# A change to a kernel

A Trainium2 kernel in raw Bass for eight cores. Each change is traced through the code before it is run; then its result is given, and at the end why.

## The inputs

From the reference program:

~~~python
D_MODEL = 1024
BATCH = 4
SEQ = 4096
DEPTH = 1
ATTN_HEADS = 4
ATTN_HEAD_DIM = 64
ATTN_WIDTH = ATTN_HEADS * 2 * ATTN_HEAD_DIM
CONV_WIDTH = D_MODEL // 2
CONV_K = 3
Q_BLOCK = 128
NORM_EPS = 1e-6
LAMBDA_PARAM_STD = 0.1
IN_SPLITS = (
    ATTN_WIDTH,
    ATTN_WIDTH,
    ATTN_WIDTH,
    ATTN_WIDTH,
    CONV_WIDTH,
    CONV_WIDTH,
    CONV_WIDTH,
    CONV_WIDTH,
    D_MODEL,
    D_MODEL,
)
IN_COLS = sum(IN_SPLITS)
kernel_name = "hybrid_diffattn_shortconv_gated_merge"
def setup_inputs(seed: int = 0) -> dict:
    key = jax.random.key(seed)
    ks = jax.random.split(key, 16)
    f32 = jnp.float32
    nrm = lambda k, shape, s: jax.random.normal(k, shape, f32) * s
    return {
        "x": nrm(ks[0], (BATCH, SEQ, D_MODEL), 1.0),
        "w_in": nrm(ks[1], (DEPTH, D_MODEL, IN_COLS), D_MODEL ** -0.5),
        "lambda_q1": nrm(ks[2], (DEPTH, ATTN_HEAD_DIM), LAMBDA_PARAM_STD),
        "lambda_k1": nrm(ks[3], (DEPTH, ATTN_HEAD_DIM), LAMBDA_PARAM_STD),
        "lambda_q2": nrm(ks[4], (DEPTH, ATTN_HEAD_DIM), LAMBDA_PARAM_STD),
        "lambda_k2": nrm(ks[5], (DEPTH, ATTN_HEAD_DIM), LAMBDA_PARAM_STD),
        "subln_gain": 1.0 + nrm(ks[6], (DEPTH, 2 * ATTN_HEAD_DIM), 0.02),
        "conv_w": nrm(ks[7], (DEPTH, CONV_K, CONV_WIDTH), CONV_K ** -0.5),
        "w_attn_o": nrm(ks[8], (DEPTH, ATTN_WIDTH, D_MODEL), ATTN_WIDTH ** -0.5),
        "w_conv_o": nrm(ks[9], (DEPTH, CONV_WIDTH, D_MODEL), CONV_WIDTH ** -0.5),
        "b_merge": nrm(ks[10], (DEPTH, 2 * D_MODEL), 0.01),
        "w_out": nrm(ks[11], (DEPTH, D_MODEL, D_MODEL), D_MODEL ** -0.5),
        "g_pre": 1.0 + nrm(ks[12], (DEPTH, D_MODEL), 0.02),
        "g_post": 1.0 + nrm(ks[13], (DEPTH, D_MODEL), 0.02),
    }
~~~

## The kernel

This version passes the check below. Parts that the changes do not touch are left out, as marked.

~~~python
import contextlib
import math
import ml_dtypes
import numpy as np
import concourse.bass as bass
import concourse.mybir as mybir
from concourse.bass_utils import run_bass_kernel_spmd
F32 = mybir.dt.float32
BF16 = mybir.dt.bfloat16
AF = mybir.ActivationFunctionType
ALU = mybir.AluOpType
D = 1024
KC = 8
NT = 4096
NOWN = 2048
NB = 16
EPS = 1e-6
LAM_INIT = 0.8 - 0.6 * math.exp(-0.3 * 0)
SLOPES = [2.0 ** (-8.0 * (i + 1) / 4) for i in range(4)]
# ... lines 20 to 35 stand in the diff
KQ_QUOTA = 1.0
BLOCKS = []
for t_ in range(4):
# ... lines 39 to 44 stand in the diff
    def diag(dl, place=None):
        return [(4 * s + dl, [(qb, qb if place is None else place) for qb in range(dl, 4)], True)]
# ... lines 47 to 53 left out
GROUPS = [(s, h) for one, two in ((3, 0), (2, 1)) for h in range(4) for s in (one, two)]
S_ORDER = [3, 0, 2, 1]
UNITS = []
for g_, (s_, h_) in enumerate(GROUPS):
# ... lines 58 to 60 left out
NG = len(GROUPS)
# ... lines 62 to 65 left out
    return sum(len(cols) for _, cols, _ in UNITS[n][3])
def exp_calls(p):
    n, kds = PIECES[p]
    _, s, h, segs, _, _ = UNITS[n]
    at = {}
    for j, cols, _ in segs:
        for qb, cb in cols:
            at[cb] = float(SLOPES[h] * 256.0 * (j - (4 * s + qb if h == 0 else 4 * s + 1.5)))
    runs = []
    for cb in sorted(at):
# ... lines 76 to 83 left out
    _, s, h, segs, first, _ = UNITS[n]
    order = []
    for j, cols, dg in segs:
        for k, (qb, cb) in enumerate(cols):
# ... lines 88 to 95 left out
    waiting, more, steps, quota = [], [], [[] for _ in range(NBLK)], 0.0
    for n in range(NBLK):
        kd, i = BLOCKS[n]
# ... lines 99 to 118 left out
KQ_EARLY = [x for step in KQ_STEPS for x in step]
KQ_LATE = late_tiles(KQ_EARLY)
# ... lines 121 to 129 stand in the diff
    lag = {"pe": 0.22, "act": 0.13, "dve": 0.13, "pool": 0.15}
    end = {}
# ... lines 132 to 134 left out
        end[item] = clock[eng] + lag[eng]
# ... lines 136 to 143 left out
    conv = []
    for q in range(16 + CONV_LAG):
        if q < 16:
            conv += ([("halo", q // 4)] if q % 4 == 0 else []) + [("cc", q // 4, q % 4), ("cx", q // 4, q % 4)]
# ... lines 148 to 159 stand in the diff
    vec = []
# ... lines 161 to 170 left out
    def av_of_group(g):
# ... lines 172 to 177 stand in the diff
        if kq:
            w = KQ_RING.get((kq[0][1], kq[0][4]))
# ... lines 180 to 193 left out
    while True:
# ... lines 195 to 198 left out
        now = clock[eng]
# ... lines 200 to 361 left out
        if eng == "dve":
            for item in vec:
                kind = item[0]
                rank = 5
                cost = 0.7
# ... lines 367 to 373 stand in the diff
                        need += [("gate", x[1] - NZ, 3)]
                    if x[0] == "zc" and 4 * x[1] + x[2] >= 2:
# ... lines 376 to 442 left out
            kind = item[0]
            if kind == "out":
                x = sides[item[1]]
# ... lines 446 to 451 stand in the diff
                elif x[0] == "cx":
# ... lines 453 to 464 left out
            elif kind == "copy_v":
                vec += [("lsum", item[1])] + [("comb", item[1], qb) for qb in range(4)]
# ... lines 467 to 474 stand in the diff
            continue
        for item in pool_q:
# ... lines 477 to 492 left out
        item, cost = ready[0][1:]
# ... lines 494 to 502 left out
        self.engine = engine
        self.seen = {}
    def wait_ge(self, sem, value):
        if self.seen.get(id(sem), 0) < value:
            self.seen[id(sem)] = value
            self.engine.wait_ge(sem, value)
def build_program():
    nc = bass.Bass("TRN2", target_bir_lowering=False)
# ... lines 511 to 517 stand in the diff
    lamv = din("lamv", [1, 256])
# ... lines 519 to 525 stand in the diff
    fsc_d = din("fsc", [128, 8])
    fone_d = din("fone", [128, 16], BF16)
# ... lines 528 to 530 left out
    side_at = {x: i for i, x in enumerate(SIDES)}
# ... lines 532 to 535 left out
    for item in order["pe"]:
        if item[0] in ("av", "avm"):
# ... lines 538 to 548 left out
    with contextlib.ExitStack() as st:
        K = 1024
        ARENA_BYTES = 212736
        arena = st.enter_context(nc.sbuf_tensor("arena", [128, ARENA_BYTES // 2], BF16))
        psum = st.enter_context(nc.psum_tensor("psum", [128, 8, 512], F32))
        def reg(off, nbytes, dt):
            assert off + nbytes <= ARENA_BYTES, (off, nbytes)
            a = arena[:, off // 2:(off + nbytes) // 2]
            return a.bitcast(F32) if dt == F32 else a
        def bank(b):
            return psum[:, b, :]
        def bank_bf16(b):
            return psum[:, b, :].bitcast(BF16)
        o = 0
        def take(n):
            nonlocal o
            r = o
            o += (n + 63) // 64 * 64
            return r
        identb = reg(take(256), 256, BF16)
        mask = reg(take(1024), 1024, BF16).rearrange("p (a q) -> p a q", a=4)
        fsc = reg(take(64), 32, F32)
        fone = reg(take(64), 32, BF16)
        gainb = reg(take(512), 512, F32)
        lamt = reg(take(1024), 1024, F32)
        small = reg(take(512), 512, F32)
        cw = reg(take(48), 48, F32)
        bm = reg(take(64), 64, F32)
# ... lines 577 to 589 stand in the diff
        V = reg(v_off, 33280, BF16).rearrange("p (j h e) -> p j h e", j=32, h=4)
        kt_off = take(32 * K)
        KT = [reg(kt_off + h * 8 * K, 8 * K, BF16) for h in range(4)]
        qt_off = take(16 * K)
        QT = [reg(qt_off + h * 4 * K, 4 * K, BF16) for h in range(4)]
        gattnT = reg(qt_off, 16 * K, BF16).rearrange("p (h t) -> p h t", h=4)
        pt_off = take(12 * K)
        oraw_off = take(2 * 2 * K)
        oraw = [reg(oraw_off + i * 2 * K, 2 * K, F32).rearrange("p (q e) -> p q e", q=4) for i in range(2)]
        gat_off = take(2 * K)
        gat = [reg(gat_off + i * K, K, BF16).rearrange("p (q e) -> p q e", q=4) for i in range(2)]
        att_t = reg(take(1024), 1024, F32)
        spare_off = take(4 * K)
# ... lines 603 to 618 stand in the diff
        wz_off = take(8 * K)
# ... lines 620 to 638 left out
        S_EPSD = small[:, 0:1]
# ... lines 640 to 647 left out
        S_LL = [small[:, 48 + 8 * i:56 + 8 * i] for i in range(2)]
# ... lines 649 to 666 stand in the diff
        d_wq = [sem(f"wq_landed{h}") for h in range(4)]
        d_const = sem("consts_landed")
# ... lines 669 to 671 left out
        d_wo = sem("wo_landed")
# ... lines 673 to 688 stand in the diff
        s_kq = sem("keys_stored")
        s_ones = sem("ones_columns_set")
# ... lines 691 to 701 left out
        s_comb = sem("maps_combined")
# ... lines 703 to 709 stand in the diff
        s_tanh = sem("side_tanh")
# ... lines 711 to 730 left out
        H = 16 * NBLK
# ... lines 732 to 746 stand in the diff
            if what == "k":
                c0 = (kd * 4 + t) * 512
# ... lines 749 to 758 left out
        def partner_keys_used(t):
            return max(k for k, x in enumerate(KQ_EARLY) if x[0] == "k" and x[1:3] == (1, t)) + 1
# ... lines 761 to 791 stand in the diff
            engine.dma_start(out=lamt, in_=lamv.partition_broadcast(128)).then_inc(d_const, 16)
# ... lines 793 to 808 stand in the diff
                if n < NB:
                    if n >= NOS:
                        sp.wait_ge(s_oadd, n - NOS + 1)
                    engine.dma_start(out=xres[n % NOS], in_=x_perm[OUT[n] * 128:(OUT[n] + 1) * 128, :]).then_inc(d_xres[n % NOS], 16)
# ... lines 813 to 823 left out
            for b in range(NOS):
                sp.wait_ge(d_out[b], 16 * len(range(b, NB - 1, NOS)))
            sp.wait_ge(d_last[0], 16)
# ... lines 827 to 866 stand in the diff
                else:
# ... lines 868 to 885 stand in the diff
                    for b in range(8 * t + 4 * kd, 8 * t + 4 * kd + 4):
# ... lines 887 to 933 left out
            def side_step(i, k):
# ... lines 935 to 946 left out
                elif x[0] == "z":
                    s, h = GROUPS[x[1]]
                    pe.wait_ge(d_wz, 16)
                    qb = k // 2
                    for kc in range(4 * (k % 2), 4 * (k % 2) + 4):
# ... lines 952 to 957 stand in the diff
                    for kc in range(KC):
                        mm = engine.matmul(bank(bk)[:, 32 * k:32 * k + 32], lhsT=ring[w % NR][:, kc, :], rhs=hTh[:, kc, :],
# ... lines 960 to 983 left out
            for m in range(NM):
# ... lines 985 to 1007 left out
                for br, half in ((0, gattnT), (1, gconvT)):
                    if m >= 2:
                        pe.wait_ge(s_mprod, 2 * (m - 2) + br + 1)
# ... lines 1011 to 1018 stand in the diff
# ... lines 1019 to 1026 left out
            for n in range(NB):
# ... lines 1028 to 1035 left out
                for half in range(2):
                    for j in range(KC):
                        mm = engine.matmul(bank(b0 + half), lhsT=yT[:, j, i * 128:(i + 1) * 128], rhs=wo[:, j, half * 512:(half + 1) * 512],
                                           start=(j == 0), stop=(j == KC - 1))
# ... lines 1040 to 1064 stand in the diff
                    engine.activation(out=S_E2, in_=S_S2, func=AF.Exp).then_inc(s_lamexp, 1)
                for what, kd, t, h in KQ_STEPS[n]:
                    act.wait_ge(s_kqmm, tile + 1)
                    engine.copy(out=kq_dst(what, kd, t, h), in_=bank(4 + tile % 4)).then_inc(s_kq, 1)
# ... lines 1069 to 1129 left out
            i = OUT[n]
# ... lines 1131 to 1191 stand in the diff
                    engine.tensor_scalar(out=cw, in0=cw, scalar1=0.5, scalar2=None, op0=ALU.mult).then_inc(s_scaled, 1)
                    engine.tensor_scalar(out=bm, in0=bm, scalar1=0.5, scalar2=None, op0=ALU.mult).then_inc(s_scaled, 1)
                    ve.wait_ge(s_lamexp, 2)
                    engine.tensor_tensor(out=S_NLAM, in0=S_E2, in1=S_E1, op=ALU.subtract).then_inc(s_lam, 1)
# ... lines 1196 to 1210 left out
            def take_side(i):
                x = SIDES[i]
                bk = SIDE_BANK[i]
# ... lines 1214 to 1219 stand in the diff
                    if g >= NZ:
                        ve.wait_ge(s_gate, 4 * (g - NZ) + 4)
                    engine.scalar_tensor_tensor(out=sz[g % NZ].rearrange("p b n -> p (b n)"), in0=tt[tanh_slot(x)], scalar=1.0, in1=bank(bk),
                                                op0=ALU.add, op1=ALU.mult).then_inc(s_out, 1)
# ... lines 1224 to 1268 left out
                engine.scalar_tensor_tensor(out=gconvT[:, c, S_ORDER[t] * 512:(S_ORDER[t] + 1) * 512], in0=tt[tanh_slot(("zc", c, t))], scalar=1.0, in1=zr[t % 2],
                                            op0=ALU.add, op1=ALU.mult).then_inc(s_cgate, 1)
# ... lines 1271 to 1301 left out
            def head_mean(g):
# ... lines 1303 to 1306 left out
                engine.tensor_scalar(out=S_MS[ob], in0=S_MS[ob], scalar1=1.0 / 128, scalar2=EPS, op0=ALU.mult, op1=ALU.add).then_inc(s_ms, 1)
            def head_gate(g, qb):
                ob = g % 2
# ... lines 1310 to 1316 stand in the diff
                ve.wait_ge(s_out, side_at["z", g] + 1)
                gv = gainb.unsqueeze(1).broadcast_to([128, 4, 128])
                engine.tensor_tensor(out=sz[g % NZ], in0=sz[g % NZ], in1=gv, op=ALU.mult).then_inc(s_zgain, 1)
# ... lines 1320 to 1382 left out
            for half in range(2):
                cols = slice(half * 512, half * 512 + 512)
                engine.scalar_tensor_tensor(out=ostage[b][:, cols], in0=ostage[b][:, cols], scalar=rsf[:, n:n + 1], in1=xres[b][:, cols],
                                            op0=ALU.mult, op1=ALU.add).then_inc(s_tail, 1)
        def gpsimd_program(engine):
# ... lines 1388 to 1407 stand in the diff
                src = w_y[src[1]] if isinstance(src, tuple) else w_chunk[src]
                engine.dma_start(out=ring[w % NR], in_=src.rearrange("p (a b) -> p a b", a=KC)).then_inc(d_ring[w % NR], 16)
# ... lines 1410 to 1434 left out
                        last_tile = [i for i, x in enumerate(SIDES) if x[0] == "kq" and KQ_RING.get((x[1], x[4])) == w - NR][-1]
# ... lines 1436 to 1484 left out
def kernel(x, w_in, lambda_q1, lambda_k1, lambda_q2, lambda_k2, subln_gain, conv_w,
# ... lines 1486 to 1497 left out
    lamv = np.concatenate([f32(lambda_q1)[0], f32(lambda_k1)[0], f32(lambda_q2)[0], f32(lambda_k2)[0]]).reshape(1, 256)
# ... lines 1499 to 1505 stand in the diff
    shared = dict(w_chunk=w_chunk, w_wide=w_wide, w_y=w_y, wo_r=wo_r, lamv=lamv, gsub=gsub, cw=cw, bm=bm, gpre=gpre, gpost=gpost,
                  identb=identb)
    per_r = []
# ... lines 1509 to 1512 left out
        mask = bf(np.concatenate([tri, tri, other, other], axis=1))
# ... lines 1514 to 1519 left out
        per_r.append((mask, f.reshape(128, 8), np.ascontiguousarray(np.stack([hi, lo], axis=3).reshape(128, 16))))
    in_maps = []
    for c in range(8):
        b, r = c // 2, c % 2
        xb = x[b].reshape(32, 128, D)
        x_perm = np.ascontiguousarray(np.concatenate([xb[r::2], xb[1 - r::2]], axis=0).reshape(NT, D))
        x_halo = np.zeros((NB, 2, D), dtype=np.float32)
        for i in range(NB):
# ... lines 1528 to 1534 stand in the diff
    out = np.empty_like(x)
# ... lines 1536 to 1539 left out
~~~

## The check

Each version is built for the chip and then run in the instruction-level simulator with its race detector on. The run must end, and the outputs must be finite and agree with the reference within bounds. A version can fail by a data race, a semaphore race, a deadlock, NaN or inf, wrong values, a read of memory that it has not written, or a refusal by the build. The simulator fills memory that was never written with NaN and refuses most reads of bytes that still belong to an earlier tile. The race detector takes semaphore waits and drains, with what follows from them, as order. Queue order serves between TensorE's matmuls and transposes, except in the row-tile case below; on another engine it does not order a compute instruction's write after an earlier compute instruction's read, whatever the distance. It also counts as data races, when nothing orders them, two engines on one PSUM bank and 32-partition quadrant, reads included; two matmuls from different row tiles of one tiling mode into one bank and quadrant; and two Pool instructions in which different Q7 cores both read or both write the same 16 partitions, the cores being counted from each operand's start partition. A wait on an engine's compute instruction covers its earlier compute instructions. Most reads of SBUF or PSUM bytes last written under another tensor's name are refused, padding included.

## Change 1, to the kernel above

~~~diff
--- before.py
+++ after.py
@@ -20,16 +20,17 @@
 NPT = 4
 NZ = 2
 NR = 6
-NX, NXN = 6, 4
+NX = 10
 NOS = 4
-TURN_FIRST = 4
-LEAD = 4
-DMA_FROM = 10
+FIRST = 4
+VECTOR_SUMS = 2
 PIECE_KDS = ((0,), (1,))
 Z_AHEAD = 0
 PACE = 0.05
 BACKLOG = 3.5
 AHEAD_MAX = 0.5
+AHEAD = 6
+SQUARE_AHEAD = 8
 CONV_LAG = 1
 TAP_RANK = 5
 JOIN_LEAD = 0.35
@@ -39,6 +40,9 @@
     BLOCKS += [(0, 4 * t_ + d_) for d_ in range(4)] + [(1, 4 * t_ + d_) for d_ in range(4)]
 BLOCKS.append((2, 0))
 NBLK = len(BLOCKS)
+STAT = [[0], [1]] + [[n, n + 1] for n in range(2, NBLK - 1, 2)] + [[NBLK - 1]]
+STAT_OF = {n: k for k, blocks in enumerate(STAT) for n in blocks}
+NSTAT = len(STAT)
 def group_units(s):
     def full(j):
         return [(j, [(qb, qb) for qb in range(4)], False)]
@@ -121,9 +125,9 @@
 KQ_RING = {("k", 2): 0, ("q", 2): 1, ("k", 3): 2, ("q", 3): 3}
 CONV_W = 4
 MERGE_W = 20
-SIDE_STEPS = {"kq": 8, "z": 8, "halo": 2, "cc": 8, "cx": 8, "cb": 8, "zc": 8}
-SIDE_MM = {"kq": 0.2155, "z": 0.228, "halo": 0.22, "cc": 0.2155, "cx": 0.2155, "cb": 0.2155, "zc": 0.2155}
-NSIDE = len(KQ_LATE) + NG + 4 + 4 * 16
+SIDE_STEPS = {"kq": 8, "z": 8, "tr": 1, "halo": 2, "cc": 8, "cx": 8, "cb": 8, "zc": 8}
+SIDE_MM = {"kq": 0.2155, "z": 0.228, "tr": 0.24, "halo": 0.22, "cc": 0.2155, "cx": 0.2155, "cb": 0.2155, "zc": 0.2155}
+NSIDE = len(KQ_LATE) + NG + NG - 1 + 4 + 4 * 16
 def deal():
     order = {"pe": [], "act": [], "dve": [], "pool": []}
     clock = {"pe": 0.0, "act": 0.0, "dve": 0.0, "pool": 0.0}
@@ -148,12 +152,12 @@
         if q >= CONV_LAG:
             conv += [("cb", (q - CONV_LAG) // 4, (q - CONV_LAG) % 4), ("zc", (q - CONV_LAG) // 4, (q - CONV_LAG) % 4)]
     kq = [("kq", *x) for x in KQ_LATE]
-    nx = {"qk": 0, "av": 0, "exp": 0, "z": 0, "mask": 0, "comb": 0, "w": 0, "conv": 0}
+    nx = {"qk": 0, "av": 0, "exp": 0, "z": 0, "tr": 0, "mask": 0, "comb": 0, "w": 0, "conv": 0}
     avm = []
     cur = None
     bank_free = {7: 0.0}
     banks = []
-    total_side = sum(SIDE_STEPS[x[0]] * SIDE_MM[x[0]] for x in kq + conv) + NG * 1.83
+    total_side = sum(SIDE_STEPS[x[0]] * SIDE_MM[x[0]] for x in kq + conv) + NG * 2.07
     total_att = sum(ncols(n) for n in range(NU))
     side_time = 0.0
     att_done = 0
@@ -172,6 +176,9 @@
         return av_of_unit([n for n in range(NU) if UNITS[n][0] == g][-1])
     def side_pick(now):
         g = UNITS[min(PIECES[min(nx["qk"], len(PIECES) - 1)][0], NU - 1)][0]
+        g_ = nx["tr"]
+        if g_ < NG - 1 and ("gate", g_, 3) in end and end["gate", g_, 3] <= now:
+            return ("tr", g_)
         z = nx["z"]
         if z < NG and (z <= g + Z_AHEAD) and (z < NZ or ("gate", z - NZ, 3) in end) and now >= end["wz"]:
             return ("z", z)
@@ -367,7 +374,7 @@
                 if kind == "out":
                     x = sides[item[1]]
                     need = [("full", item[1])]
-                    cost = {"halo": 0.42}.get(x[0], 0.69)
+                    cost = {"halo": 0.42, "tr": 0.36}.get(x[0], 0.69)
                     if x[0] in ("z", "zc"):
                         need.append(("tanh", item[1]))
                     if x[0] == "z" and x[1] >= NZ:
@@ -446,6 +453,8 @@
                 bank_free[banks[item[1]]] = end[item]
                 if x[0] == "kq":
                     end[("sideout", *x)] = end[item]
+                elif x[0] == "tr":
+                    end["turned", x[1]] = end[item]
                 elif x[0] == "z":
                     end["z_in", x[1]] = end[item]
                     vec.append(("zgain", x[1]))
@@ -467,8 +476,6 @@
                 vec += [("sq", item[1], qb) for qb in range(4)] + [("ms", item[1])]
             elif kind == "comb":
                 nx["comb"] += 1
-            elif kind == "gate" and item[2] == 3:
-                end["turned", item[1]] = end[item] + 4.5
             elif kind == "ms":
                 pool_q.append(("rs", item[1]))
                 vec += [("gate", item[1], qb) for qb in range(4)]
@@ -511,7 +518,8 @@
     def din(name, shape, dt=F32):
         return nc.dram_tensor(name, list(shape), dt, kind="ExternalInput").ap()
     x_perm = din("x_perm", [NT, D])
-    x_halo = din("x_halo", [32, D])
+    x_turn = din("x_turn", [32, 128, KC * 128])
+    x_halo = din("x_halo", [128, KC * 32])
     w_chunk = din("w_chunk", [48, 128, KC * 128])
     w_wide = din("w_wide", [2, 128, KC * 512])
     wo_r = din("wo_r", [128, 8 * D])
@@ -519,7 +527,7 @@
     gsub = din("gsub", [1, 128])
     cw_d = din("cw", [128, 12])
     bm_d = din("bm", [128, 16])
-    gpre_d = din("gpre", [1, D])
+    gpre_d = din("gpre", [128, KC])
     gpost_d = din("gpost", [1, D])
     identb_d = din("identb", [128, 128], BF16)
     mask_d = din("mask", [128, 512], BF16)
@@ -577,13 +585,14 @@
         stats = reg(take(1024), 1024, F32)
         hpair = reg(take(128), 128, F32).rearrange("p (b n) -> p b n", b=NB)
         hcc = reg(take(128), 128, F32)
+        gcol = reg(take(64), 32, F32)
+        onesb = reg(take(256), 256, BF16)
         g_off = take(4 * K)
-        gpre = reg(g_off, 4 * K, F32)
         gpost = reg(g_off, 4 * K, F32)
         raw = reg(g_off, 4160, F32).rearrange("p (m q e) -> p m q e", m=2, q=4)
-        assert g_off + 4160 <= 9 * K
-        assert o <= 9 * K, o
-        o = 9 * K
+        assert g_off + 4160 <= 9 * K + 512
+        assert o <= 9 * K + 512, o
+        o = 9 * K + 512
         hTo = reg(take(32 * K), 32 * K, BF16).rearrange("p (a b) -> p a b", a=KC)
         hTh = reg(take(512), 512, BF16).rearrange("p (a b) -> p a b", a=KC)
         v_off = take(33280)
@@ -603,16 +612,19 @@
         PT = [reg(a, 4 * K, BF16).rearrange("p (a q) -> p a q", a=4) for a in (pt_off, pt_off + 4 * K, pt_off + 8 * K, spare_off)[:NPT]]
         late_ring = [take(2 * K), take(2 * K)]
         r0 = o
-        x_off = [take(4 * K) for _ in range(4)] + [spare_off, pt_off + 8 * K]
-        xring = [reg(a, 4 * K, F32) for a in x_off]
-        xn_off = [take(2 * K) for _ in range(2)] + [pt_off, pt_off + 2 * K]
-        xn = [reg(a, 2 * K, BF16) for a in xn_off]
-        junk = reg(pt_off + 4 * K, 2 * K, BF16)
+        take(20 * K)
         hTp = [reg(take(8 * K), 8 * K, BF16).rearrange("p (a b) -> p a b", a=KC) for _ in range(2)]
         wk = [reg(take(2 * K), 2 * K, BF16).rearrange("p (a b) -> p a b", a=KC) for _ in range(4)]
-        wq = [reg(take(2 * K), 2 * K, BF16).rearrange("p (a b) -> p a b", a=KC) for _ in range(4)]
-        wv = [reg(a, 2 * K, BF16).rearrange("p (a b) -> p a b", a=2) for a in late_ring + [oraw_off, gat_off]]
-        grow = reg(kt_off, 4 * K, F32)
+        wq = [reg(take(2 * K), 2 * K, BF16).rearrange("p (a b) -> p a b", a=KC) for _ in range(2)]
+        wv = [reg(take(2 * K), 2 * K, BF16).rearrange("p (a b) -> p a b", a=2) for _ in range(4)]
+        xr = reg(pt_off, 40 * K, F32).rearrange("p (n a b) -> p n a b", n=NX, a=KC)
+        assert pt_off + 40 * K <= r0 + 13 * K
+        squares = [reg(qt_off + (2 + i) * 4 * K, 4 * K, F32) for i in range(2)]
+        sums = [reg(r0 + (13 + i) * K, K, F32) for i in range(2)]
+        roots = [reg(r0 + (15 + i) * K, K, F32) for i in range(2)]
+        rms = [reg(r0 + (17 + i) * K, K, F32) for i in range(2)]
+        sum_hi, sum_lo = [reg(take(512), 512, BF16) for _ in range(2)]
+        lam_t = reg(r0 + 19 * K + 512, 512, F32)
         assert o <= ARENA_BYTES, o
         o = r0
         ring = [reg(a, 2 * K, BF16).rearrange("p (a b) -> p a b", a=KC) for a in [take(2 * K) for _ in range(4)] + late_ring]
@@ -649,18 +661,13 @@
         S_SS = [small[:, 64 + 4 * i:68 + 4 * i] for i in range(2)]
         S_MS = [small[:, 72 + 4 * i:76 + 4 * i] for i in range(2)]
         S_RS = [small[:, 80 + 4 * i:84 + 4 * i] for i in range(2)]
-        ss0 = stats[:, 0:40]
-        sd0 = stats[:, 40:80]
-        rs0 = stats[:, 80:120]
         ssf = stats[:, 120:152]
         sdf = stats[:, 152:168]
         rsf = stats[:, 168:184]
         def sem(name):
             return st.enter_context(nc.semaphore("s_" + name))
         d_x = [sem(f"x_landed{b}") for b in range(NX)]
-        d_turn = [sem(f"block_turned{b}") for b in range(NXN)]
-        d_ident = sem("ident_landed")
-        d_grow = sem("grow_landed")
+        d_gcol = sem("gain_landed")
         d_fsc = sem("fsc_landed")
         d_wv = [sem(f"wv_landed{q}") for q in range(4)]
         d_wk = [sem(f"wk_landed{h}") for h in range(4)]
@@ -673,16 +680,18 @@
         d_xres = [sem(f"xres_landed{b}") for b in range(NOS)]
         d_out = [sem(f"out_stored{b}") for b in range(NOS)]
         d_last = [sem(f"last_stored{b}") for b in range(2)]
-        s_onerow = sem("one_row_set")
         s_eps = sem("eps_set")
-        s_grow = sem("gain_row_spread")
-        s_gpre = sem("gpre_copied")
+        s_onesb = sem("ones_set")
         s_square = sem("block_squared")
-        s_root = sem("block_root")
-        s_recip = sem("block_reciprocal")
-        s_normed = sem("block_normed")
-        s_turned = sem("block_transposed")
-        s_ht = sem("block_stored")
+        s_level = sem("square_sums_halved")
+        s_sum = sem("square_sums")
+        s_vsum = sem("square_sums_by_vector")
+        s_hi = sem("sums_rounded")
+        s_lo = sem("sums_rest")
+        s_sqmm = sem("sums_spread")
+        s_root = sem("sums_root")
+        s_recip = sem("sums_reciprocal")
+        s_normed = sem("columns_normed")
         s_vmm = sem("values_summed")
         s_v = sem("values_stored")
         s_kqmm = sem("keys_summed")
@@ -703,7 +712,6 @@
         s_sq = sem("heads_squared")
         s_ms = sem("head_mean_squares")
         s_rs = sem("head_norms")
-        d_gturn = [sem("gate_turned_%d" % i) for i in range(2)]
         s_gate = sem("heads_gated")
         s_full = sem("side_tile_full")
         s_out = sem("side_tile_taken")
@@ -732,15 +740,16 @@
         n_tanh = len(tanh_tiles)
         def x_source(n):
             kd, i = BLOCKS[n]
-            return x_halo if kd == 2 else x_perm[(kd * 16 + i) * 128:(kd * 16 + i + 1) * 128, :]
-        def by_dma(n):
-            return DMA_FROM <= n < NBLK - 1
-        def stored(n):
-            return sum(1 for k in range(n + 1) if not by_dma(k))
-        def turned(n):
-            return 16 * sum(1 for k in range(n + 1) if by_dma(k) and k % NXN == n % NXN)
-        def rows_of(n):
+            return x_halo if kd == 2 else x_turn[kd * 16 + i]
+        def tokens_of(n):
             return 32 if BLOCKS[n][0] == 2 else 128
+        def normed(n):
+            return KC * (STAT_OF[n] + 1)
+        def wait_sums(queue, n):
+            if n < VECTOR_SUMS:
+                queue.wait_ge(s_vsum, n + 1)
+            else:
+                queue.wait_ge(s_sum, n - VECTOR_SUMS + 1)
         def x_landed(n):
             return 16 * (n // NX + 1)
         def kq_dst(what, kd, t, h):
@@ -761,31 +770,19 @@
         def sync_program(engine):
             sp = Once(engine)
             def x_load(n):
-                if n >= NBLK:
-                    return
                 if n >= NX:
-                    sp.wait_ge(s_normed, n - NX + 1)
-                engine.dma_start(out=xring[n % NX][0:rows_of(n), :], in_=x_source(n)).then_inc(d_x[n % NX], 16)
-            def turn_block(n):
-                if not by_dma(n):
-                    return
-                kd, i = BLOCKS[n]
-                sp.wait_ge(s_normed, n + 1)
-                if kd == 1 and i >= 8:
-                    sp.wait_ge(s_kqmm, partner_keys_used(i // 4 - 2))
-                    sp.wait_ge(s_vmm, 8 * (i // 4 - 2) + 8)
-                dst = hTo[:, :, i * 128:(i + 1) * 128] if kd == 0 else hTp[(i // 4) % 2][:, :, (i % 4) * 128:(i % 4 + 1) * 128]
-                engine.dma_start_transpose(out=dst, in_=xn[n % NXN]).then_inc(d_turn[n % NXN], 16)
+                    sp.wait_ge(s_normed, normed(n - NX))
+                w = KC * tokens_of(n)
+                engine.dma_start(out=xr[:, n % NX, :, :].rearrange("p a b -> p (a b)")[:, 0:w], in_=x_source(n)).then_inc(d_x[n % NX], 16)
             x_load(0)
-            engine.dma_start(out=identb, in_=identb_d).then_inc(d_ident, 16)
-            engine.dma_start(out=grow[0:1, :], in_=gpre_d).then_inc(d_grow, 16)
+            engine.dma_start(out=gcol, in_=gpre_d).then_inc(d_gcol, 16)
             engine.dma_start(out=fsc, in_=fsc_d).then_inc(d_fsc, 16)
             x_load(1)
+            x_load(2)
             sp.wait_ge(d_wv[0], 16)
-            x_load(2)
+            x_load(3)
             sp.wait_ge(d_wv[2], 16)
-            x_load(3)
-            for n in range(4, 13):
+            for n in range(4, NX):
                 x_load(n)
             engine.dma_start(out=fone, in_=fone_d).then_inc(d_const, 16)
             engine.dma_start(out=mask, in_=mask_d.rearrange("p (a q) -> p a q", a=4)).then_inc(d_const, 16)
@@ -793,16 +790,9 @@
             engine.dma_start(out=cw, in_=cw_d).then_inc(d_const, 16)
             engine.dma_start(out=bm, in_=bm_d).then_inc(d_const, 16)
             engine.dma_start(out=gainb, in_=gsub.partition_broadcast(128)).then_inc(d_const, 16)
-            for n in range(13, NBLK):
-                turn_block(n - NX)
+            engine.dma_start(out=identb, in_=identb_d).then_inc(d_const, 16)
+            for n in range(NX, NBLK):
                 x_load(n)
-            for n in range(NBLK - NX, NBLK):
-                turn_block(n)
-            for g in range(NG - 1):
-                s, h = GROUPS[g]
-                sp.wait_ge(s_gate, 4 * g + 4)
-                engine.dma_start_transpose(out=gattnT[:, h, s * 512:(s + 1) * 512].rearrange("p (a q) -> p a q", a=4),
-                                           in_=gat[g % 2].rearrange("p q e -> p (q e)")).then_inc(d_gturn[g % 2], 16)
             sp.wait_ge(s_comb, 4 * NG)
             engine.dma_start(out=gpost, in_=gpost_d.partition_broadcast(128)).then_inc(d_gpost, 16)
             def residual(n):
@@ -827,40 +817,32 @@
             sp.wait_ge(d_last[1], 16)
         def tensor_program(engine):
             pe = Once(engine)
-            pe.wait_ge(s_onerow, 1)
-            pe.wait_ge(d_grow, 16)
-            for half in range(2):
-                engine.matmul(bank(6 + half), lhsT=att_t[0:1, 0:128], rhs=grow[0:1, half * 512:(half + 1) * 512],
-                              start=True, stop=True).then_inc(s_grow, 1)
+            def sums_spread(k):
+                if k >= NSTAT:
+                    return
+                w = sum(tokens_of(n) for n in STAT[k])
+                pe.wait_ge(s_onesb, 1)
+                pe.wait_ge(s_hi, k + 1)
+                pe.wait_ge(s_lo, k + 1)
+                if k >= 2:
+                    pe.wait_ge(s_root, k - 1)
+                engine.matmul(bank(k % 2)[:, 0:w], lhsT=onesb, rhs=sum_hi[:, 0:w], start=True, stop=False)
+                engine.matmul(bank(k % 2)[:, 0:w], lhsT=onesb, rhs=sum_lo[:, 0:w], start=False, stop=True).then_inc(s_sqmm, 1)
             def block_ready(n):
-                if by_dma(n):
-                    pe.wait_ge(d_turn[n % NXN], turned(n))
-                else:
-                    pe.wait_ge(s_ht, stored(n))
-            def transposes(n):
-                if n >= NBLK or by_dma(n):
-                    return
-                rows, nb, bk = rows_of(n), n % NXN, stored(n) % 2
-                pe.wait_ge(d_ident, 16)
-                pe.wait_ge(s_normed, n + 1)
-                if stored(n) > 2:
-                    pe.wait_ge(s_ht, stored(n) - 2)
-                for kc in range(KC):
-                    mm = engine.transpose(bank_bf16(bk)[:, kc * 128:kc * 128 + rows], xn[nb][0:rows, kc * 128:(kc + 1) * 128],
-                                          identb[0:rows, 0:rows])
-                mm.then_inc(s_turned, 1)
-            def values(n):
+                pe.wait_ge(s_normed, normed(n))
+            def value_bank(n):
+                return 2 + n if n < FIRST else 2 + n % 2
+            def values(n, steps=range(KC)):
                 kd, i = BLOCKS[n]
                 block_ready(n)
-                if n >= 2:
+                if n >= FIRST:
                     pe.wait_ge(s_v, n - 1)
-                for kc in range(KC):
-                    if n == 0 and kc == 6:
-                        transposes(1)
+                for kc in steps:
                     pe.wait_ge(d_wv[kc // 2], 16)
                     h = hTo[:, kc, i * 128:(i + 1) * 128] if kd == 0 else hTp[(i // 4) % 2][:, kc, (i % 4) * 128:(i % 4 + 1) * 128]
-                    mm = engine.matmul(bank(2 + n % 2), lhsT=h, rhs=wv[kc // 2][:, kc % 2, :], start=(kc == 0), stop=(kc == KC - 1))
-                mm.then_inc(s_vmm, 1)
+                    mm = engine.matmul(bank(value_bank(n)), lhsT=h, rhs=wv[kc // 2][:, kc % 2, :], start=(kc == 0), stop=(kc == KC - 1))
+                if kc == KC - 1:
+                    mm.then_inc(s_vmm, 1)
             def kq_step(what, kd, t, h, bk, kc):
                 if (what, h) in KQ_RING and (what, kd, t, h) in KQ_LATE:
                     w = ring[KQ_RING[what, h]]
@@ -868,18 +850,19 @@
                     w = wk[h] if what == "k" else wq[h]
                 rhs = hTo[:, kc, t * 512:(t + 1) * 512] if kd == 0 else hTp[t % 2][:, kc, :]
                 return engine.matmul(bank(bk), lhsT=w[:, kc, :], rhs=rhs, start=(kc == 0), stop=(kc == KC - 1))
-            transposes(0)
+            sums_spread(0)
+            sums_spread(1)
             tile = 0
+            spread = 2
             for n in range(NBLK):
-                if n >= TURN_FIRST:
-                    transposes(n + 1)
                 if BLOCKS[n][0] != 2:
                     values(n)
-                if 0 < n < TURN_FIRST:
-                    transposes(n + 1)
+                while spread < NSTAT and STAT[spread][0] <= n + AHEAD:
+                    sums_spread(spread)
+                    spread += 1
                 for what, kd, t, h in KQ_STEPS[n]:
-                    if tile == 0:
-                        pe.wait_ge(s_gpre, 2)
+                    if tile < 4:
+                        pe.wait_ge(s_v, FIRST)
                     if tile >= 4:
                         pe.wait_ge(s_kq, tile - 3)
                     pe.wait_ge((d_wk if what == "k" else d_wq)[h], 16)
@@ -952,6 +935,12 @@
                         i0 = (4 * s + qb) * 128
                         mm = engine.matmul(bank(bk)[:, qb * 128:(qb + 1) * 128], lhsT=hTo[:, kc, i0:i0 + 128], rhs=wz[:, kc, h * 128:(h + 1) * 128],
                                            start=(qb == 0 and kc == 0), stop=(kc == KC - 1), skip_group_check=True)
+                elif x[0] == "tr":
+                    g = x[1]
+                    pe.wait_ge(d_const, 112)
+                    pe.wait_ge(s_gate, 4 * g + 4)
+                    for qb in range(4):
+                        mm = engine.transpose(bank_bf16(bk)[:, qb * 128:(qb + 1) * 128], gat[g % 2][:, qb, :], identb)
                 elif x[0] == "halo":
                     w = CONV_W + 4 * x[1] + k
                     pe.wait_ge(d_ring[w % NR], ring_landed(w))
@@ -1011,8 +1000,7 @@
                     if m < 4:
                         if br == 0:
                             last = max(g for g in range(NG - 1) if GROUPS[g][0] == t)
-                            for b in range(2):
-                                pe.wait_ge(d_gturn[b], 16 * len(range(b, last + 1, 2)))
+                            pe.wait_ge(s_out, side_at["tr", last] + 1)
                             if m == LAST_TURN:
                                 pe.wait_ge(s_lasttaken, 1)
                         else:
@@ -1040,25 +1028,48 @@
                     mm.then_inc(s_omm, 1)
         def scalar_program(engine):
             act = Once(engine)
-            def statistics(n):
+            def square(n):
                 if n >= NBLK:
                     return
-                rows, b = rows_of(n), n % NX
-                act.wait_ge(d_x[b], x_landed(n))
-                engine.activation(out=junk[0:rows, :], in_=xring[b][0:rows, :], func=AF.Square,
-                                  accum_out=ss0[0:rows, n:n + 1]).then_inc(s_square, 1)
-                act.wait_ge(s_square, n + 1)
+                w = KC * tokens_of(n)
+                act.wait_ge(d_x[n % NX], x_landed(n))
+                if n >= 2:
+                    wait_sums(act, n - 2)
+                engine.activation(out=squares[n % 2][:, 0:w], in_=xr[:, n % NX, :, :].rearrange("p a b -> p (a b)")[:, 0:w],
+                                  func=AF.Square).then_inc(s_square, 1)
+            def round_sums(k):
+                if k >= NSTAT:
+                    return
+                w = sum(tokens_of(n) for n in STAT[k])
+                wait_sums(act, STAT[k][-1])
+                if k:
+                    act.wait_ge(s_sqmm, k)
+                engine.copy(out=sum_hi[:, 0:w], in_=sums[k % 2][:, 0:w]).then_inc(s_hi, 1)
+            def root(k):
+                if k >= NSTAT:
+                    return
+                w = sum(tokens_of(n) for n in STAT[k])
                 act.wait_ge(s_eps, 1)
-                engine.activation(out=sd0[0:rows, n:n + 1], in_=ss0[0:rows, n:n + 1], func=AF.Sqrt, bias=S_EPSD[0:rows, :],
-                                  scale=1.0 / D).then_inc(s_root, 1)
-            for n in range(3):
-                statistics(n)
+                act.wait_ge(s_sqmm, k + 1)
+                if k >= 2:
+                    act.wait_ge(s_recip, k - 1)
+                engine.activation(out=roots[k % 2][:, 0:w], in_=bank(k % 2)[:, 0:w], func=AF.Sqrt, bias=S_EPSD, scale=1.0 / D).then_inc(s_root, 1)
+            square(0)
+            round_sums(0)
+            square(1)
+            root(0)
+            round_sums(1)
+            root(1)
+            squared, rounded, rooted = 2, 2, 2
             tile = 0
             for n in range(NBLK):
-                if n <= LEAD:
-                    statistics(n + 3)
-                if n >= LEAD:
-                    statistics(n + 4)
+                while squared < NBLK and squared <= n + SQUARE_AHEAD:
+                    square(squared)
+                    squared += 1
+                while rounded < NSTAT and STAT[rounded][0] <= n + AHEAD:
+                    round_sums(rounded)
+                    root(rounded)
+                    rounded += 1
                 if n == NBLK - 4:
                     act.wait_ge(s_lamsum, 2)
                     engine.activation(out=S_E1, in_=S_S1, func=AF.Exp).then_inc(s_lamexp, 1)
@@ -1131,61 +1142,72 @@
             engine.dma_start(out=out_own[i * 128:(i + 1) * 128, 512:1024], in_=ostage[n % NOS][:, 512:1024]).then_inc(d_last[1], 16)
         def vector_program(engine):
             ve = Once(engine)
-            engine.memset(att_t[0:1, 0:128], 1.0).then_inc(s_onerow, 1)
-            for half in range(2):
-                ve.wait_ge(s_grow, half + 1)
-                engine.tensor_copy(out=gpre[:, half * 512:(half + 1) * 512], in_=bank(6 + half)).then_inc(s_gpre, 1)
-            def norm(n):
-                if n >= NBLK:
+            def sum_squares(n):
+                ve.wait_ge(s_square, n + 1)
+                engine.tensor_reduce(out=sums[STAT_OF[n] % 2][:, 0:128], in_=squares[n % 2].rearrange("p (a b) -> p b a", a=KC),
+                                     axis=mybir.AxisListType.X, op=ALU.add).then_inc(s_vsum, 1)
+            def rest_of_sums(k):
+                if k >= NSTAT:
                     return
-                rows, b, nb = rows_of(n), n % NX, n % NXN
-                ve.wait_ge(s_root, n + 1)
-                engine.reciprocal(out=rs0[0:rows, n:n + 1], in_=sd0[0:rows, n:n + 1]).then_inc(s_recip, 1)
-                ve.wait_ge(s_recip, n + 1)
-                ve.wait_ge(s_gpre, 2)
-                if n >= NXN and by_dma(n - NXN):
-                    ve.wait_ge(d_turn[nb], turned(n - NXN))
-                elif n >= NXN:
-                    ve.wait_ge(s_turned, stored(n - NXN))
-                engine.scalar_tensor_tensor(out=xn[nb][0:rows, :], in0=xring[b][0:rows, :], scalar=rs0[0:rows, n:n + 1],
-                                            in1=gpre[0:rows, :], op0=ALU.mult, op1=ALU.mult).then_inc(s_normed, 1)
-            def store_block(n):
-                if n >= NBLK or by_dma(n):
+                w = sum(tokens_of(n) for n in STAT[k])
+                ve.wait_ge(s_hi, k + 1)
+                if k:
+                    ve.wait_ge(s_sqmm, k)
+                engine.tensor_tensor(out=sum_lo[:, 0:w], in0=sums[k % 2][:, 0:w], in1=sum_hi[:, 0:w], op=ALU.subtract).then_inc(s_lo, 1)
+            def norm(k):
+                if k >= NSTAT:
                     return
-                kd, i = BLOCKS[n]
-                if kd == 0:
-                    dst = hTo[:, :, i * 128:(i + 1) * 128]
-                elif kd == 1:
-                    dst = hTp[(i // 4) % 2][:, :, (i % 4) * 128:(i % 4 + 1) * 128]
-                    if i >= 8:
-                        ve.wait_ge(s_kqmm, partner_keys_used(i // 4 - 2))
-                        ve.wait_ge(s_vmm, 8 * (i // 4 - 2) + 8)
-                else:
-                    dst = hTh
-                ve.wait_ge(s_turned, stored(n))
-                engine.tensor_copy(out=dst, in_=bank_bf16(stored(n) % 2).rearrange("p (a b) -> p a b", a=KC)[:, :, 0:rows_of(n)]).then_inc(s_ht, 1)
+                w = sum(tokens_of(n) for n in STAT[k])
+                nt, n0 = tokens_of(STAT[k][0]), STAT[k][0]
+                kd, i = BLOCKS[n0]
+                ve.wait_ge(s_root, k + 1)
+                engine.reciprocal(out=rms[k % 2][:, 0:w], in_=roots[k % 2][:, 0:w]).then_inc(s_recip, 1)
+                ve.wait_ge(s_recip, k + 1)
+                ve.wait_ge(d_gcol, 16)
+                if kd == 1 and i >= 8:
+                    ve.wait_ge(s_kqmm, partner_keys_used(i // 4 - 2))
+                    ve.wait_ge(s_vmm, 8 * (i // 4 - 2) + 8)
+                for kc in range(KC):
+                    if kd == 0:
+                        dst = hTo[:, kc, i * 128:i * 128 + w]
+                    elif kd == 1:
+                        dst = hTp[(i // 4) % 2][:, kc, (i % 4) * 128:(i % 4) * 128 + w]
+                    else:
+                        dst = hTh[:, kc, :]
+                    if kd == 2:
+                        src = xr[:, n0 % NX, :, :].rearrange("p a b -> p (a b)")[:, kc * 32:kc * 32 + 32]
+                    else:
+                        src = xr[:, n0 % NX:n0 % NX + len(STAT[k]), kc, :]
+                        dst = dst.rearrange("p (a b) -> p a b", b=128)
+                    in1 = rms[k % 2][:, 0:w] if kd == 2 else rms[k % 2][:, 0:w].rearrange("p (a b) -> p a b", b=128)
+                    engine.scalar_tensor_tensor(out=dst, in0=src, scalar=gcol[:, kc:kc + 1], in1=in1, op0=ALU.mult,
+                                                op1=ALU.mult).then_inc(s_normed, 1)
             def store_values(n):
                 kd, i = BLOCKS[n]
                 ve.wait_ge(d_fsc, 16)
                 ve.wait_ge(s_vmm, n + 1)
                 fb = fsc[:, kd * 4:kd * 4 + 4].unsqueeze(2).broadcast_to([128, 4, 128])
-                engine.tensor_tensor(out=V[:, kd * 16 + i, :, 0:128], in0=bank(2 + n % 2).rearrange("p (h e) -> p h e", h=4), in1=fb,
+                engine.tensor_tensor(out=V[:, kd * 16 + i, :, 0:128], in0=bank(2 + n if n < FIRST else 2 + n % 2).rearrange("p (h e) -> p h e", h=4), in1=fb,
                                      op=ALU.mult).then_inc(s_v, 1)
+            sum_squares(0)
+            rest_of_sums(0)
+            sum_squares(1)
             norm(0)
-            store_block(0)
+            rest_of_sums(1)
             norm(1)
+            made = 2
             for n in range(NBLK):
-                store_block(n + 1)
-                if n == LEAD:
-                    norm(n + 2)
+                while made < NSTAT and STAT[made][0] <= n + AHEAD:
+                    rest_of_sums(made)
+                    norm(made)
+                    made += 1
                 if BLOCKS[n][0] != 2:
                     store_values(n)
-                norm(n + 2 if n < LEAD else n + 3)
                 if n == NBLK - 4:
-                    ve.wait_ge(d_const, 96)
-                    engine.scalar_tensor_tensor(out=att_t[:, 0:64], in0=lamt[:, 0:64], scalar=1.0, in1=lamt[:, 64:128],
+                    ve.wait_ge(d_const, 112)
+                    engine.scalar_tensor_tensor(out=lam_t[:, 0:64], in0=lamt[:, 0:64], scalar=1.0, in1=lamt[:, 64:128],
                                                 op0=ALU.mult, op1=ALU.mult, accum_out=S_S1).then_inc(s_lamsum, 1)
-                    engine.scalar_tensor_tensor(out=att_t[:, 64:128], in0=lamt[:, 128:192], scalar=1.0, in1=lamt[:, 192:256],
+                    engine.scalar_tensor_tensor(out=lam_t[:, 64:128], in0=lamt[:, 128:192], scalar=1.0, in1=lamt[:, 192:256],
                                                 op0=ALU.mult, op1=ALU.mult, accum_out=S_S2).then_inc(s_lamsum, 1)
                     engine.tensor_scalar(out=gainb, in0=gainb, scalar1=float(0.5 * (1.0 - LAM_INIT)), scalar2=None,
                                          op0=ALU.mult).then_inc(s_scaled, 1)
@@ -1214,6 +1236,9 @@
                 ve.wait_ge(s_full, i + 1)
                 if x[0] == "kq":
                     engine.tensor_copy(out=kq_dst(*x[1:]), in_=bank(bk)).then_inc(s_out, 1)
+                elif x[0] == "tr":
+                    s, h = GROUPS[x[1]]
+                    engine.tensor_copy(out=gattnT[:, h, s * 512:(s + 1) * 512], in_=bank_bf16(bk)[:, 0:512]).then_inc(s_out, 1)
                 elif x[0] == "z":
                     g = x[1]
                     ve.wait_ge(s_tanh, tanh_rank[i])
@@ -1310,7 +1335,7 @@
                 ve.wait_ge(s_rs, 2 * g + 2)
                 ve.wait_ge(s_zgain, g + 1)
                 if g >= 2:
-                    ve.wait_ge(d_gturn[ob], 16 * (g // 2))
+                    ve.wait_ge(s_out, side_at["tr", g - 2] + 1)
                 engine.scalar_tensor_tensor(out=gat[ob][:, qb, :], in0=oraw[ob][:, qb, :], scalar=S_RS[ob][:, qb:qb + 1],
                                             in1=sz[g % NZ][:, qb, :], op0=ALU.mult, op1=ALU.mult).then_inc(s_gate, 1)
             def z_gain(g):
@@ -1388,20 +1413,40 @@
             po = Once(engine)
             engine.memset(S_EPSD, EPS).then_inc(s_eps, 1)
             engine.memset(S_NEGH, -0.5).then_inc(s_eps, 1)
+            engine.memset(onesb, 1.0).then_inc(s_onesb, 1)
             for q in range(4):
                 engine.dma_start(out=wv[q], in_=w_wide[0][:, q * 1024:(q + 1) * 1024].rearrange("p (a b) -> p a b", a=2)).then_inc(d_wv[q], 16)
-            for h in range(4):
-                po.wait_ge(d_x[2 + h], 16)
+            def halve_squares(n):
+                w = tokens_of(n)
+                sq = squares[n % 2]
+                k = STAT_OF[n]
+                c0 = 128 * (n - STAT[k][0])
+                n0 = n - VECTOR_SUMS
+                po.wait_ge(s_square, n + 1)
+                engine.tensor_tensor(out=sq[:, 0:4 * w], in0=sq[:, 0:4 * w], in1=sq[:, 4 * w:8 * w], op=ALU.add).then_inc(s_level, 1)
+                po.wait_ge(s_level, 2 * n0 + 1)
+                engine.tensor_tensor(out=sq[:, 0:2 * w], in0=sq[:, 0:2 * w], in1=sq[:, 2 * w:4 * w], op=ALU.add).then_inc(s_level, 1)
+                po.wait_ge(s_level, 2 * n0 + 2)
+                if k >= 2:
+                    po.wait_ge(s_lo, k - 1)
+                engine.tensor_tensor(out=sums[k % 2][:, c0:c0 + w], in0=sq[:, 0:w], in1=sq[:, w:2 * w], op=ALU.add).then_inc(s_sum, 1)
+            def key_weight(h):
                 engine.dma_start(out=wk[h], in_=w_chunk[4 + h].rearrange("p (a b) -> p a b", a=KC)).then_inc(d_wk[h], 16)
-            for h in range(2):
-                po.wait_ge(d_x[2 * h], 32)
+            def query_weight(h):
                 engine.dma_start(out=wq[h], in_=w_chunk[h].rearrange("p (a b) -> p a b", a=KC)).then_inc(d_wq[h], 16)
-            po.wait_ge(d_const, 96)
-            for kd in range(2):
-                engine.tensor_copy(out=V[:, kd * 16:kd * 16 + 16, :, 128:130],
-                                   in_=fone[:, kd * 8:kd * 8 + 8].rearrange("p (h e) -> p h e", h=4).unsqueeze(1).broadcast_to(
-                                       [128, 16, 4, 2])).then_inc(s_ones, 1)
-            po.wait_ge(s_normed, NBLK)
+            for n in range(VECTOR_SUMS, NBLK):
+                if 2 <= n < 6:
+                    key_weight(n - 2)
+                elif 6 <= n < 8:
+                    query_weight(n - 6)
+                halve_squares(n)
+                if n == 12:
+                    po.wait_ge(d_const, 112)
+                    for kd in range(2):
+                        engine.tensor_copy(out=V[:, kd * 16:kd * 16 + 16, :, 128:130],
+                                           in_=fone[:, kd * 8:kd * 8 + 8].rearrange("p (h e) -> p h e", h=4).unsqueeze(1).broadcast_to(
+                                               [128, 16, 4, 2])).then_inc(s_ones, 1)
+            po.wait_ge(s_normed, KC * NSTAT)
             engine.dma_start(out=wz, in_=w_wide[1].rearrange("p (a b) -> p a b", a=KC)).then_inc(d_wz, 16)
             def weight(w):
                 src = w_order[w]
@@ -1499,7 +1544,7 @@
     gsub = f32(subln_gain)[0].reshape(1, 128)
     cw = np.ascontiguousarray(f32(conv_w)[0].reshape(3, 4, 128).transpose(2, 1, 0).reshape(128, 12))
     bm = np.ascontiguousarray(f32(b_merge)[0].reshape(16, 128).T)
-    gpre = f32(g_pre)[0].reshape(1, D)
+    gpre = np.ascontiguousarray(f32(g_pre)[0].reshape(KC, 128).T)
     gpost = f32(g_post)[0].reshape(1, D)
     identb = bf(np.eye(128))
     kk = np.arange(128)
@@ -1528,7 +1573,9 @@
             first = 128 * (2 * i + r)
             if first >= 2:
                 x_halo[i] = x[b][first - 2:first]
-        in_maps.append(dict(x_perm=x_perm, x_halo=x_halo.reshape(32, D), mask=per_r[r][0], fsc=per_r[r][1], fone=per_r[r][2],
+        x_turn = np.ascontiguousarray(x_perm.reshape(32, 128, KC, 128).transpose(0, 3, 2, 1).reshape(32, 128, KC * 128))
+        x_halo = np.ascontiguousarray(x_halo.reshape(32, KC, 128).transpose(2, 1, 0).reshape(128, KC * 32))
+        in_maps.append(dict(x_perm=x_perm, x_turn=x_turn, x_halo=x_halo, mask=per_r[r][0], fsc=per_r[r][1], fone=per_r[r][2],
                             **shared))
     nc = _get_program()
     res = run_bass_kernel_spmd(nc, in_maps, core_ids=list(range(8)))
~~~

### Trace

1. The diff, in order.
- Constants: NX=10, FIRST=4, VECTOR_SUMS=2, AHEAD=6, SQUARE_AHEAD=8. STAT groups blocks as [0],[1],[2,3],…,[30,31],[32], so NSTAT=18.
- deal: a new side kind "tr" (one step), and "turned" is now set by its out item.
- Inputs: x_turn, x_halo and gpre arrive with features on partitions.
- Arena: gcol, onesb, a 40 KiB xr, squares in QT[2..3], sums, roots, rms, sum_hi, sum_lo, lam_t; wv moved; wq cut to two.
- Semaphores: s_level, s_sum, s_vsum, s_hi, s_lo, s_sqmm and others are new; d_turn, d_gturn, s_ht are gone.
- Sync: direct loads of xr, and identb joins d_const.
- TensorE: sums_spread into banks 0/1, values in banks 2 to 5 at first, "tr" transposes.
- ScalarE: square, round_sums, root. VectorE: sum_squares, rest_of_sums, norm, the "tr" copy. Pool: onesb, halve_squares, weight loads.
- Host: the layouts.

2. Arena bytes. The small regions up to g_off come to 5184, and raw ends at 9344, under 9728. From 9728: hTo to 42496, hTh 43008, V 76288, KT 109056, QT 125440 (pt_off), PT 137728, oraw 141824, gat 143872, att_t 144896, spare 148992, late_ring 153088 (r0). Then 20 KiB to 173568, hTp 189952, wk 198144, wq 202240, wv 210432, sum_hi/lo 211456. The limit is 212736, so it fits. xr ends at 125440+40960=166400, which equals r0+13K. The sums start there.

3. Shapes. x_turn transposes to (block, feature, KC, token), matching `xr` as (n, a, b). A pair such as n=12,13 uses slots 2 and 3; NX is even, so no pair wraps. Block 32 uses slot 2 with 8*32=256 flat elements, and hTh has 8x32 columns. gcol is [128,8]. The shapes agree.

4. Constants. fone, mask, lamt, cw, bm, gainb and identb make seven DMAs, 112. The printed waits now say 112, and nothing issued before these DMAs on the sync queue waits for a norm.

5. Slot reuse in xr. Load n=10 waits for `normed(0)`=8. norm(0) follows s_root 1, which ScalarE issues after square(0). A wait on an engine's compute instruction covers its earlier compute instructions, so the read is over before the DMA. Closed.

6. Value banks. Blocks 0 to 3 use banks 2,3,4,5; block 4 uses bank 2 after s_v≥3; block 6 uses bank 2 after s_v≥5, which covers block 4. Key tiles 0 to 3 use banks 4 to 7 after s_v≥4. The first needs token block 3, so it is no earlier than n=3, after values(3) is issued. No bank collision.

7. "tr". The transposes wait for `s_gate, 4 * g + 4`; the copy waits for s_full; head_gate(g) waits for the copy of g-2. gattnT over QT[h] is written after the QK matmuls, which precede the transposes on TensorE. The Trainium skill (PSUM page) allows a transpose to write the input dtype to PSUM, here 1 KiB in one bank. The line that advances nx["tr"] is left out; no verdict rests on it.

8. The startup sum chain, buffers first. squares has two slots and sums has two slots. Does each reuse have its wait? square(n) waits for the sums of n-2, and halve_squares waits for s_lo k-1 before writing sums[k%2]. rest_of_sums(k-2) is what raises s_lo to k-1, and it waits for s_hi, so the ScalarE read is over too. In-place halving is separated by s_level 2*n0+1 and 2*n0+2. No race here.

9. Do those waits form a cycle across queues? ScalarE before the loop issues square(0), round_sums(0), square(1), root(0), round_sums(1), root(1). So s_square=2 and s_hi=2. VectorE has rest_of_sums(0), (1), so s_lo=2, and norms 0 and 1. TensorE issued sums_spread(0) and (1). All of these can finish.

10. ScalarE at n=0 runs `while squared < NBLK and squared <= n + SQUARE_AHEAD`, that is square(2) to square(8), before any round_sums(2).
- square(2), (3) wait for s_vsum 1, 2: met.
- square(4) waits for s_sum 4-2-2+1=1: halve(2), k=2, needs s_lo 1: met.
- square(5) waits for s_sum 2: halve(3), s_lo 1: met.
- square(6) waits for s_sum 3: halve(4), k=3, s_lo 2: met.
- square(7) waits for s_sum 4: halve(5), s_lo 2: met.
- square(8) calls `wait_sums(act, 6)`, s_sum≥6-2+1=5, which is halve(6).

11. halve(6) on Pool: STAT_OF[6]=4, so before the third add `po.wait_ge(s_lo, k - 1)` asks for s_lo≥3. Only rest_of_sums increments s_lo, and the third is rest_of_sums(2). That one begins with `ve.wait_ge(s_hi, 3)`. Only round_sums increments s_hi, and the third is round_sums(2). On ScalarE round_sums(2) stands after square(8) in the same n=0 trip. Does another queue supply it? VectorE's n=0 trip sits in rest_of_sums(2); TensorE, after values(0), sits in sums_spread(2), also on s_hi≥3. Neither helps.

12. The cycle is: ScalarE square(8) waits on Pool halve(6), Pool on VectorE rest_of_sums(2), VectorE on ScalarE round_sums(2), itself queued behind square(8). Each wait blocks its in-order queue, and timing has no part in it. The Trainium skill (Debugging Trainium Hangs) names an unsatisfiable set of semaphore waits as a cause of a hang. Block 8 would be in xr slot 8, loaded freely, so the load neither delays nor avoids this.

13. Weighing. The layout, shapes and PSUM banks hold on the printed lines, and no earlier fault appears before the n=0 trip. The look-ahead of eight squares runs past what two sums slots permit: square(7) is the last that can start. This stop is certain on every schedule, so the forecast is a run that never ends, met well before any output value exists.

Verdict before the run: it deadlocks (chance of passing: 3 in 100).

### Result

The version deadlocked.

~~~text
DeadlockException: Deadlock detected!
simulate(): machine quiescent with 5 timeline(s) still parked — deadlock:
  Core 0: ACT waits for PL, PL waits for DVE, DVE waits for ACT.
  Core 0: ACT is stuck at I-193 (EventSemaphore, just before kernel.py:1038): s_square_sums (Sem148) is 4 and must be >= 5. PL I-9985 (TensorTensor, kernel.py:1432) would add 1, but comes 1 instruction after I-9984, where PL is stuck; 26 more instructions would add to it.
  Core 0: PL is stuck at I-9984 (EventSemaphore, just before kernel.py:1432): s_sums_rest (Sem151) is 2 and must be >= 3. DVE I-8175 (TensorTensor, kernel.py:1156) would add 1, but comes 2 instructions after I-8173, where DVE is stuck; 15 more instructions would add to it.
  Core 0: DVE is stuck at I-8173 (EventSemaphore, just before kernel.py:1156): s_sums_rounded (Sem150) is 2 and must be >= 3. ACT I-195 (TensorCopy, kernel.py:1047) would add 1, but comes 2 instructions after I-193, where ACT is stuck; 15 more instructions would add to it.
  Core 0: SP is stuck at I-71 (EventSemaphore, just before kernel.py:776): s_columns_normed (Sem155) is 16 and must be >= 24. DVE I-8179 (TensorScalarPtr, kernel.py:1183) would add 1, but comes 6 instructions after I-8173, where DVE is stuck; 127 more instructions would add to it.
  Core 0: PE is stuck at I-1682 (EventSemaphore, just before kernel.py:829): s_sums_rounded (Sem150) is 2 and must be >= 3. ACT I-195 (TensorCopy, kernel.py:1047) would add 1, but comes 2 instructions after I-193, where ACT is stuck; 15 more instructions would add to it.
~~~

## Trying a fix

Steps 9 to 12 found it: ScalarE waits for s_square_sums 5 (has 4), Pool for s_sums_rest 3 (has 2), VectorE for s_sums_rounded 3 (has 2). SQUARE_AHEAD = 8 set it off. Seven stops before square(8), yet still supplies block 7 to round_sums(4) under AHEAD = 6.

~~~diff
--- before.py
+++ after.py
@@ -31,5 +31,5 @@
 AHEAD_MAX = 0.5
 AHEAD = 6
-SQUARE_AHEAD = 8
+SQUARE_AHEAD = 7
 CONV_LAG = 1
 TAP_RANK = 5
~~~

At n=0 square(7) needs only s_sum 4, then round_sums(2) to (4) find their sums. At later trips round_sums(m // 2 - 2) always precedes square(m), and n+7 covers each rounded pair. No storage or count changes. The remaining risk lies behind the stop: VectorE waits for partner keys already at trips 14 and 22, and their schedule and the later overlays rest on left-out lines. Chance of passing: 77 in 100.

The patched version passed the check.

The run confirms that one square less of look-ahead ends the circular wait and that the later partner-key waits and overlays hold in the simulator; the patched version was not run on a chip. It cures the fault, adds no wait, and gives up only one square of lead. With `AHEAD = 6` and this order of the loops the value is exact: with 6 for `SQUARE_AHEAD`, round_sums(4) would wait for block 7, whose square would be queued behind it. No other printed place needs mending.

## Why change 1 failed

An in-order queue stops at its first unmet wait, so an instruction must not depend, through other queues, on one placed later in its own. The rule follows from the code's waits. Before the change, `statistics(n)` wrote its own column of `ss0` and waited for no other engine's reuse of a sums slot, so its lead could close no cycle through such a slot. The Trainium skill (Debugging Trainium Hangs) names unsatisfiable semaphore waits as a cause of hangs, so a chip would hang too (not run).

The trace in hindsight. The forecast of a deadlock was right, and steps 10 to 12 decided it. Recounted: the arena's startup layout reaches 211456 of 212736 bytes, xr ends at 166400, and d_const takes seven DMAs, 112. Step 6's "no earlier than n=3" leans on KQ_STEPS, whose construction is left out, and step 7 says that the line advancing nx["tr"] is left out. The failing run stopped before those parts. The patched version ran through them and passed, with the banks and the "tr" lines unchanged; it shows that they hold together, not what the left-out lines say.

To carry over. When one queue is given a look-ahead over a ring of slots, follow the furthest item it issues through the other engines' waits, and see whether the chain returns to an instruction queued later on that same engine.
